# A change to a kernel

A Trainium2 kernel in raw Bass. Each change is traced through the code before it is run; then its result is given, and at the end why.

## The inputs

From the reference program:

~~~python
D_MODEL = 1024
BATCH = 1
SEQ = 1024
DEPTH = 1
GLA_HEADS = 4
GLA_DV = D_MODEL // GLA_HEADS
GLA_DK = GLA_DV // 2
GLA_RANK = 16
GLA_TAU = 16.0
GLA_CHUNK = 64
SWA_HD = 64
SWA_HEADS = D_MODEL // SWA_HD
SWA_KV_HEADS = 2
SWA_WINDOW = 128
ROPE_DIM = SWA_HD // 4
ROPE_THETA = 500000.0
D_FF = 2816
CONV_W = 3
N_BRANCH = 2
LN_EPS = 1e-5
RMS_EPS = 1e-6
ALPHA = (2.0 * DEPTH) ** 0.25
BETA = (8.0 * DEPTH) ** -0.25
N_MOD = 6
SPLITS = (
    GLA_HEADS * GLA_DK,
    GLA_HEADS * GLA_DK,
    GLA_HEADS * GLA_DV,
    GLA_HEADS * GLA_DV,
    GLA_RANK,
    SWA_HEADS * SWA_HD,
    SWA_KV_HEADS * SWA_HD,
    SWA_KV_HEADS * SWA_HD,
    N_BRANCH * D_MODEL,
)
D_IN = sum(SPLITS)
SPLIT_POINTS = tuple(int(v) for v in np.cumsum(SPLITS)[:-1])
_first_inputs = first_inputs
_narrow_inputs = first_inputs
DEPTH_2 = 2
GRID_W = 64
CTX_LEN = 256
N_EVEN = (DEPTH_2 + 1) // 2
N_ODD = DEPTH_2 // 2
NORM_EPS = 1e-6
ROPE_BASE = 10000.0
RET_HEADS = 8
RET_HD = 64
RWKV_HEADS = 8
def setup_inputs(seed=0):
    out = dict(first_inputs(seed))
    for name, value in second_inputs(seed + 1).items():
        if name != "x":
            out[name + "_2"] = value
    return out
def setup_inputs(seed=0):
    import zlib
    import numpy as np
    out = dict(_drawn_inputs(seed))
    spreads = {}
    factors = {}
    for name, (base, spread) in spreads.items():
        noise = np.random.default_rng([zlib.crc32(name.encode()), seed]).standard_normal(out[name].shape)
        drawn = base * np.exp(spread * noise) if base else spread * noise
        out[name] = __import__('jax').numpy.asarray(drawn.astype(out[name].dtype))
    for name, factor in factors.items():
        out[name] = (out[name] * factor).astype(out[name].dtype)
    return out
~~~

## The kernel

This version passes the check below. Parts that the changes do not touch are left out, as marked.

~~~python
import math
from collections import namedtuple
from contextlib import ExitStack, contextmanager
import numpy as np
import concourse.bass as bass
from concourse import mybir
F32 = mybir.dt.float32
I32 = mybir.dt.int32
U32 = mybir.dt.uint32
F32R = mybir.dt.float32r
ALU = mybir.AluOpType
ACT = mybir.ActivationFunctionType
AX_X = mybir.AxisListType.X
P = 128
D = 1024
KC = D // P
SEQ = 1024
NT = SEQ // P
CTX = 256
NTC = CTX // P
ALL = CTX + SEQ
NTA = ALL // P
D_FF = 2816
FC = D_FF // P
ALPHA = 2.0 ** 0.25
DMA = 16
# ... lines 27 to 30 left out
        def sb(label, shape, dt=F32):
            return mem.enter_context(nc.sbuf_tensor(f"{name}_{label}", shape, dt))
        def ps(label, shape=(P, 512), dt=F32):
            return mem.enter_context(nc.psum_tensor(f"{name}_{label}", list(shape), dt))
# ... lines 35 to 38 left out
def rows(start, n=P):
    return bass.ds(start, n)
def col_view(vec):
    return vec.rearrange("(k p) -> p k", p=P)
def ada_stage(nc, jobs):
    W = 512
    for n, (cs, w, b, out) in enumerate(jobs):
        M, N = len(cs), w.shape[1]
# ... lines 47 to 50 left out
            bias = sb("bias", [M, N])
# ... lines 52 to 107 left out
def gemm_stage(nc, name, hi, lo, kc, ntiles, w, out, width=512):
    N = w.shape[1]
# ... lines 110 to 119 left out
    with stage(nc, name, "w_even", "w_odd", "hi_done", "lo_done", "mm", "act_free", "dve_free", "out_even", "out_odd") as (block, s, sb, ps):
        w_buf = sb("w_buf", [P, 2, kc, width])
        w_hi = sb("w_hi", [P, 2, kc, width], F32R) if split else w_buf
        w_lo = sb("w_lo", [P, 2, kc, width], F32R) if split else None
        o_buf = sb("o_buf", [P, 2, ntiles, width])
        acc = [ps(f"acc{i}") for i in range(nb)]
        w_v = w.rearrange("(k p) n -> p k n", p=P)
        o_v = out.rearrange("(t p) n -> p t n", p=P)
        def strips(eng, body, behind=None):
# ... lines 129 to 150 left out
            def load(st, par, col, wd):
                if not isinstance(st, int) or st >= 2:
                    if split:
                        sp.wait_ge(s.lo_done, st - 1)
                    else:
                        sp.wait_ge(s.mm, (st - 1) * ntiles)
                sp.dma_start(w_buf[:, par, :, :wd], w_v[:, :, bass.ds(col, wd)]).then_inc((s.w_even, s.w_odd)[par], DMA)
# ... lines 158 to 176 left out
        def evacuate(eng, which, free):
            def body(st, par, col, wd):
                if not isinstance(st, int) or st >= 2:
                    eng.wait_ge(s.out_even if par == 0 else s.out_odd, (st - par) * (DMA // 2))
                for t in range(which, ntiles, 2):
                    bank = (par * ntiles + t) % nb
# ... lines 183 to 190 left out
        def _(act):
            act.sem_inc(s.act_free, nb // 2)
            def split_hi(st, par, col, wd):
                if split:
                    act.wait_ge((s.w_even, s.w_odd)[par], (st - par) * (DMA // 2) + DMA)
                    if not isinstance(st, int) or st >= 2:
                        act.wait_ge(s.mm, (st - 1) * ntiles)
                    act.activation(w_hi[:, par, :, :wd], w_buf[:, par, :, :wd], ACT.Copy).then_inc(s.hi_done, 1)
            strips(act, split_hi, evacuate(act, 0, s.act_free))
        @block.vector
        def _(dve):
            dve.sem_inc(s.dve_free, nb // 2)
            def split_lo(st, par, col, wd):
                if split:
                    dve.wait_ge(s.hi_done, st + 1)
                    dve.tensor_tensor(w_lo[:, par, :, :wd], w_buf[:, par, :, :wd], w_hi[:, par, :, :wd], ALU.subtract).then_inc(s.lo_done, 1)
            strips(dve, split_lo, evacuate(dve, 1, s.dve_free))
        @block.gpsimd
        def _(pool):
            def store(st, par, col, wd):
                pool.wait_ge(s.act_free, (st + 1) * half + nb // 2)
                pool.wait_ge(s.dve_free, (st + 1) * half + nb // 2)
                pool.dma_start(o_v[:, :, bass.ds(col, wd)], o_buf[:, par, :, :wd]).then_inc(
                    s.out_even if par == 0 else s.out_odd, DMA)
# ... lines 215 to 220 stand in the diff
    with stage(nc, name, "rows_in", "x_even", "x_odd", "r_even", "r_odd", "gated", "x_free", "chain", "xn", "turned", "ps_free", "var", "std", "kept_even", "kept_odd", "cols") as (block, s, sb, ps):
        x = sb("x", [P, 2, D])
        r = sb("r", [P, 2, D]) if res is not None else None
        gate_row = sb("gate_row", [P, D]) if res is not None else None
# ... lines 225 to 232 left out
        acc = [ps(f"acc{i}") for i in range(4)]
# ... lines 234 to 280 left out
            def store(i, par):
                if keeps:
                    pool.wait_ge(s.chain, 2 * i + par + 1)
                    pool.dma_start(keep[bass.ds(i * (2 * P) + par * P, P), :],
                                   (xn if final is not None else x)[:, par]).then_inc((s.kept_even, s.kept_odd)[par], DMA)
# ... lines 286 to 371 left out
C_Q, C_K, C_V, C_R, C_LR, C_QB, C_GA, C_GB = 0, 512, 1024, 2048, 3072, 3088, 4368, 5392
GH, GDK, GDV, CH = 4, 128, 256, 64
LN_END = (D // P) * P
def gla_tables():
    j, i = np.arange(P)[:, None], np.arange(P)[None, :]
    same = (j // CH) == (i // CH)
    prefix = (same & (j <= i)).astype(np.float32) / 16.0
# ... lines 379 to 387 stand in the diff
        blr = sb("blr", [1, 512])
        ones = sb("ones", [1, P])
# ... lines 390 to 398 left out
        e_cum = sb("e_cum", [P, 512])
# ... lines 400 to 409 left out
        sq = sb("sq", [P, GDV])
        ss = sb("ss", [P, GH])
# ... lines 412 to 417 stand in the diff
        pg = ps("pg", [P, 1024])
        po = ps("po", [P, GH, GDV])
        pl = ps("pl")
        @block.sync
        def _(sp):
            sp.dma_start(wlr[:], w_lr).then_inc(s.const, DMA)
            sp.dma_start(blr[:], b_lr.rearrange("(a n) -> a n", a=1)).then_inc(s.const, DMA)
            sp.dma_start(prefix[:], t_prefix).then_inc(s.const, DMA)
            sp.dma_start(suffix[:], t_suffix).then_inc(s.const, DMA)
            sp.dma_start(causal[:], t_causal).then_inc(s.const, DMA)
            for h in range(GH):
                sp.dma_start(g_row[:, h, :], norm_g.partition_broadcast(P)).then_inc(s.const, DMA)
            def load(i, par):
                if not isinstance(i, int):
                    sp.wait_ge(s.y, 2 * i + (par - 1))
# ... lines 433 to 438 stand in the diff
                load(i, 0)
# ... lines 440 to 448 stand in the diff
        @block.tensor
        def _(pe):
            pe.wait_ge(s.const, 9 * DMA)
            pe.wait_ge(s.init, 1)
            def turn(t, par):
                x = x_all[:, par]
                arrived(pe, t, par)
                pe.transpose(pl[:16, :P], x[:, C_LR:C_LR + 16], ident[:]).then_inc(s.lrT, 1)
                for h in range(GH):
                    pe.transpose(pq[:, h * P:(h + 1) * P], x[:, C_Q + h * P:C_Q + (h + 1) * P], ident[:])
                for h in range(GH):
                    op = pe.transpose(pk[:, h * P:(h + 1) * P], x[:, C_K + h * P:C_K + (h + 1) * P], ident[:])
                op.then_inc(s.turned, 1)
# ... lines 462 to 465 left out
            def attend(t, par, more):
# ... lines 467 to 504 left out
        def _(act):
# ... lines 506 to 508 left out
            def log_gate(t):
# ... lines 510 to 514 left out
                act.activation(za[:], za[:], ACT.Ln, bias=1.0).then_inc(s.ln1, 1)
            def body(t, par, more):
                act.wait_ge(s.gsum, t + 1)
                act.activation(e_cum[:], pg[:, :512], ACT.Exp)
                act.activation(e_suf[:], pg[:, 512:], ACT.Exp).then_inc(s.e_cum, 1)
                act.wait_ge(s.dmid, t + 1)
                act.activation(e_up[:], dmid[:], ACT.Exp)
                act.activation(e_dn[:], dmid[:], ACT.Exp, scale=-1.0).then_inc(s.e_mid, 1)
                if more:
                    low_rank(t + 1)
                arrived(act, t, par)
                if not isinstance(t, int) or t:
# ... lines 527 to 532 stand in the diff
                for h in range(GH):
                    act.activation(sq[:], po[:, h, :], ACT.Square, accum_out=ss[:, h:h + 1])
                    act.drain()
                act.sem_inc(s.sq, 1)
                act.wait_ge(s.var, t + 1)
                act.activation(rs[:], ss[:], ACT.Sqrt).then_inc(s.std, 1)
# ... lines 539 to 617 left out
SH, SHD, SKV = 16, 64, 2
NEG = -1.0e30
ROPE_F = 8
# ... lines 621 to 626 left out
def swa_tables():
# ... lines 628 to 630 left out
    mask = np.concatenate([prev, cur], 1).astype(np.float32)
    first = np.concatenate([np.full((P, P), NEG), cur], 1).astype(np.float32)
    freq = (500000.0 ** (-(np.arange(0, 16, 2, dtype=np.float32) / 16))).astype(np.float32)
    return mask, first, np.tile(freq, NT)[None, :]
def reduced_sine(dve, out, ang, turns, quarter):
# ... lines 636 to 645 left out
    dve.scalar_tensor_tensor(out, turns, -PI_3, out, ALU.mult, ALU.add)
    dve.drain()
    if quarter:
        dve.tensor_scalar(out, out, quarter * TWO_PI, None, ALU.add)
# ... lines 650 to 661 stand in the diff
        ang = sb("ang", [P, NT, ROPE_F])
        turns = sb("turns", [P, NT, ROPE_F])
# ... lines 664 to 670 stand in the diff
        qT = sb("qT", [P, 8, P])
        kT = sb("kT", [P, 2, 2, P])
        vv = sb("vv", [P, 2, P])
        sc = sb("sc", [P, 2, 4, 256])
# ... lines 675 to 842 stand in the diff
                dve.tensor_reduce(mx[:, hs].rearrange("p (b a) -> p a b", a=2), sc[:, g % 2].rearrange("p (a b) k -> p a b k", a=2), AX_X, ALU.max)
                dve.drain()
                dve.tensor_tensor(mx[:, hs], mx[:, hs], sink[:, hs], ALU.max)
                dve.drain()
                dve.tensor_scalar(nm[:, hs], mx[:, hs], -1.0, None, ALU.mult)
# ... lines 848 to 891 stand in the diff
        taps = sb("taps", [P, 4, 2 * FC])
        w_buf = sb("w_buf", [P, 2, KC, P])
        w_hi = sb("w_hi", [P, 2, 2, KC, P], F32R)
        w_lo = sb("w_lo", [P, 2, 2, KC, P], F32R)
        cv = sb("cv", [P, 2, SEQ])
        acc = [[ps(f"acc{i}{j}", [P, SEQ]) for j in range(2)] for i in range(2)]
        w_v = w_up.rearrange("(k p) n -> p k n", p=P)
        def strips(eng, body, behind):
# ... lines 900 to 938 left out
            def split_hi(j, par):
                act.wait_ge(s.w_in, j * (2 * DMA) + 2 * DMA)
                if not isinstance(j, int):
                    act.wait_ge(s.mm, (j - 1) * 2)
                act.activation(w_hi[:, par], w_buf[:], ACT.Copy).then_inc(s.hi_done, 1)
# ... lines 944 to 961 left out
            def split_lo(j, par):
                dve.wait_ge(s.hi_done, j + 1)
                dve.tensor_tensor(w_lo[:, par], w_buf[:], w_hi[:, par], ALU.subtract).then_inc(s.lo_done, 1)
# ... lines 965 to 978 left out
def turn_stage(nc, name, ident, parts, ntiles, hi, lo, gates=None):
# ... lines 980 to 984 left out
        acc = [ps(f"acc{i}") for i in range(4)]
# ... lines 986 to 988 left out
            def load(i, par):
                if not isinstance(i, int):
                    sp.wait_ge(s.turned, 4 * i + (2 * par - 2))
                t = rows(i * (2 * P) + par * P)
                for n in range(len(parts)):
                    sp.dma_start(x[:, par, n], parts[n][t, :]).then_inc((s.x_even, s.x_odd)[par], DMA)
                    if gates:
                        sp.dma_start(z[:, par, n], gates[n][t, :]).then_inc((s.x_even, s.x_odd)[par], DMA)
# ... lines 997 to 1037 left out
            def multiply(i, par):
                if gates:
                    dve.wait_ge(s.silu, 2 * i + par + 1)
                    dve.tensor_tensor(x[:, par], x[:, par], z[:, par], ALU.mult).then_inc(s.gated, 1)
# ... lines 1042 to 1056 left out
HN, HD = 8, 64
# ... lines 1058 to 1062 left out
    ang = np.concatenate([(t // 64).astype(np.float32)[:, None] * inv, (t % 64).astype(np.float32)[:, None] * inv], -1).astype(np.float32)
# ... lines 1064 to 1068 left out
    pos = np.arange(P, dtype=np.float32)
# ... lines 1070 to 1089 left out
        kv = sb("kv", [P, NTA, 2, 4, HD])
        run = sb("run", [P, 2, 2, 4, HD])
        qT = sb("qT", [P, 4, P])
        kT = sb("kT", [P, 4, P])
        qd = sb("qd", [P, 2, 2, 4, P])
        am = sb("am", [P, 2, 2, 4, P])
        sq = sb("sq", [P, HN, HD])
# ... lines 1097 to 1104 left out
        po = ps("po", [P, HN, HD])
        cur = sb("cur", [P, 2, 1024])
        st = sb("st", [P, 2, 2, 4, P])
# ... lines 1108 to 1140 left out
            def store(i, par):
                sp.wait_ge(s.y, 2 * i + par + 1)
                sp.dma_start(YB2[rows(i * (2 * P) + par * P), 0:512], y[:].rearrange("p h d -> p (h d)")).then_inc(s.stored, DMA)
# ... lines 1144 to 1346 left out
    before, behind = np.ones((P, NTA), np.float32), np.ones((P, NTA), np.float32)
    before[0, 0] = before[0, NTC] = 0.0
# ... lines 1349 to 1362 left out
        sq = sb("sq", [P, HN, HD])
# ... lines 1364 to 1370 left out
        pt = ps("pt", [P, 2, P])
        pl = [[ps(f"pl{i}{d}") for d in range(2)] for i in range(2)]
        def tiles(eng, body, ahead=None):
# ... lines 1374 to 1396 left out
            def load(i, par, which):
                for n in which:
                    off = (1, 0, 2)[n]
                    sp.dma_start(x[:, par, n], U2p[rows(i * (2 * P) + (par * P + off)), U_SHIFT:EVEN_IN]).then_inc(
                        (s.side_even, s.side_odd)[par] if n else (s.self_even, s.self_odd)[par], DMA)
# ... lines 1402 to 1430 left out
            def store(t, par, ahead):
                ahead()
                pool.wait_ge(s.k_done, t + 1)
                done = (s.stored_even, s.stored_odd)[par]
                pool.dma_start(PC[rows(t * P), 1024:1536], okk[:, par]).then_inc(done, DMA)
                pool.dma_start(PC[rows(t * P), 1536:], dots[:, par]).then_inc(done, DMA)
                pool.dma_start(PD[:, rows(t * P), :].rearrange("d p n -> p d n"), od[:, par].rearrange("p d a n -> p d (a n)")).then_inc(done, DMA)
# ... lines 1438 to 1531 left out
BASE = 16
# ... lines 1533 to 1536 left out
    sums = np.zeros((2, P, 3, P), np.float32)
# ... lines 1538 to 1542 left out
        before = (j < t) if d == 0 else (j > t)
# ... lines 1544 to 1569 left out
    def in_order(part):
        for at in range(-3, UNITS + 1):
            for what, ahead in PERIOD:
                n = at + ahead
                if 0 <= n < UNITS:
                    part(what, n, n // 2, n % 2)
# ... lines 1576 to 1588 left out
        sums = sb("sums", [P, 2, 3, P])
# ... lines 1590 to 1599 left out
        kT = sb("kT", [P, 4, P])
# ... lines 1601 to 1606 left out
        T = sb("T", [P, HN, P])
# ... lines 1608 to 1929 left out
        sq = sb("sq", [P, HN, HD])
        mean = sb("mean", [P, HN, 1])
        var = sb("var", [P, HN, 1])
# ... lines 1933 to 1964 left out
            def store(i, par):
                pool.wait_ge(s.y_done, 2 * i + par + 1)
                pool.dma_start(YB2[rows(i * (2 * P) + par * P), 512:1024], y[:, par]).then_inc((s.stored_even, s.stored_odd)[par], DMA)
# ... lines 1968 to 2026 left out
GRID_C, GRID_R = 64, 16
# ... lines 2028 to 2032 left out
    ang = (np.float32(2.0 * math.pi / SEQ) * np.arange(SEQ, dtype=np.float32)[:, None] * bands[None]).astype(np.float32)
# ... lines 2034 to 2043 left out
    before, behind = np.ones((P, NT), np.float32), np.ones((P, NT), np.float32)
    before[0, 0] = 0.0
# ... lines 2046 to 2060 left out
            def load(i, par):
                if not isinstance(i, int):
                    sp.wait_ge(s.y_done, 2 * i + (par - 1))
                for n in range(3):
                    sp.dma_start(x[:, par, n], U3p[rows(i * (2 * P) + (par * P + n)), 0:W]).then_inc((s.x_even, s.x_odd)[par], DMA)
# ... lines 2066 to 2113 left out
        ang = sb("ang", [64, SEQ])
        turns = sb("turns", [64, SEQ])
        arg = sb("arg", [64, SEQ])
# ... lines 2117 to 2203 left out
        acc = [[[ps(f"acc{i}{n}{r}") for r in range(2)] for n in range(2)] for i in range(2)]
# ... lines 2205 to 2267 left out
        acc = [[[ps(f"acc{i}{n}{r}") for r in range(2)] for n in range(2)] for i in range(2)]
# ... lines 2269 to 2377 left out
    lo = np.clip(q - WIN_C // 2, 0, GRID_C - WIN_C)
# ... lines 2379 to 2392 left out
        pt = ps("pt")
        acc = ps("acc")
# ... lines 2395 to 2421 left out
def na_stage(nc, ident, U3, KV3, BIAS, NA):
    NR = 2 * WIN_R - 1
    WK = WIN_R * GRID_C
    NK = WK + CTX
    NP_ = NK // P
    HP = HN // 2
# ... lines 2428 to 2432 left out
        kT = sb("kT", [P, HP * ALL])
        qT = sb("qT", [P, HP * SEQ + GRID_C])
        vc = sb("vc", [P, NTC, 512])
        vl = sb("vl", [P, 2 * NT, 512])
        bias = sb("bias", [P, HP * NR, GRID_C])
        qbd = sb("qbd", [P, 2, P])
        sc = sb("sc", [P, 2, NK])
        mx = sb("mx", [P, 2])
        sm = sb("sm", [P, 4])
        pT = sb("pT", [P, 2, NP_, P])
        y = sb("y", [P, NU, HD])
        pS = [ps(f"pS{i}", [P, 1024]) for i in range(2)]
# ... lines 2445 to 2602 left out
def tables():
    prefix, suffix, causal = gla_tables()
    mask, first, freq = swa_tables()
    rope, dist, q_pos, k_pos = retention_tables()
    sums, ends, pairs, level, eye16 = rwkv_tables()
# ... lines 2608 to 2631 left out
def split_pair(nc, name, tokens):
    with nc.sbuf_tensor(f"{name}_hi", [P, KC, tokens], F32R) as hi, nc.sbuf_tensor(f"{name}_lo", [P, KC, tokens], F32R) as lo:
        yield hi, lo
def program(nc, T):
    def scratch(name, *shape):
        return nc.dram_tensor(name, shape, F32, kind="Internal").ap()
# ... lines 2638 to 2644 stand in the diff
    PC, PD = scratch("PC", ALL, 3 * 512 + HN), scratch("PD", 2, ALL, 3 * 512)
    RW = scratch("RW", 2, ALL, 512)
    AD = [scratch(f"AD{d}", HN * NB * (BASE * P + BASE)) for d in range(2)]
    TD = [[scratch(f"TD{d}{k}", HN * NB * (BASE * P + BASE)) for k in range(2)] for d in range(2)]
# ... lines 2649 to 2660 left out
    with nc.sbuf_tensor("ident", [P, P], F32) as ident:
        start_stage(nc, ident, T["t_eye"], (U2p, U3p))
        ada_stage(nc, [([T["c"][0]], T["w_ada"][0], T["b_ada"][0], mod1)]
                  + [([T["c_2"][0], T["c_ctx_2"]], T["ada_w_2"][n], T["ada_b_2"][n], mod2[n]) for n in range(2)])
        with split_pair(nc, "h1", SEQ) as (hi, lo):
# ... lines 2666 to 2674 stand in the diff
        with nc.sbuf_tensor("fT", [P, FC, SEQ], F32) as fT:
            with split_pair(nc, "h2", SEQ) as (hi, lo):
                hT = fT[:, 0:KC, :]
# ... lines 2678 to 2722 left out
    arrays, T = {}, {}
# ... lines 2724 to 2726 left out
        T[name] = nc.dram_tensor(f"in_{name}", a.shape, mybir.dt.from_np(a.dtype), kind="ExternalInput").ap()
# ... lines 2728 to 2731 left out
~~~

## The check

Each version is built for the chip and then run in the instruction-level simulator with its race detector on. The run must end, and the outputs must be finite and agree with the reference within bounds. A version can fail by a data race, a semaphore race, a deadlock, NaN or inf, wrong values, a read of memory that it has not written, or a refusal by the build. The simulator fills memory that was never written with NaN and refuses most reads of bytes that still belong to an earlier tile. The race detector takes semaphore waits and drains, with what follows from them, as order. Queue order serves between TensorE's matmuls and transposes, except in the row-tile case below; on another engine it does not order a compute instruction's write after an earlier compute instruction's read, whatever the distance. It also counts as data races, when nothing orders them, two engines on one PSUM bank and 32-partition quadrant, reads included; two matmuls from different row tiles of one tiling mode into one bank and quadrant; and two Pool instructions in which different Q7 cores both read or both write the same 16 partitions, the cores being counted from each operand's start partition. A wait on an engine's compute instruction covers its earlier compute instructions. Most reads of SBUF or PSUM bytes last written under another tensor's name are refused, padding included.

## Change 1, to the kernel above

~~~diff
--- before.py
+++ after.py
@@ -215,6 +215,80 @@
             strips(pool, store)
             pool.wait_ge(s.out_even, DMA * ((total + 1) // 2))
             pool.wait_ge(s.out_odd, DMA * (total // 2))
+RAW = 4
+OUT = 4
+G_SIGNALS = ("g_hi", "g_lo", "g_mm", "g_act", "g_dve") + tuple(f"g_raw{i}" for i in range(RAW)) + tuple(f"g_out{i}" for i in range(OUT))
+def cut(start, stop, parts):
+    wd = -(-(stop - start) // parts // 4) * 4
+    return [(c, min(wd, stop - c)) for c in range(start, stop, wd)]
+def gemm_units(s, sb, ps, hi, lo, nt, w, out, strips):
+    width = max(wd for _, wd in strips)
+    raw = sb("g_raw", [P, RAW, width])
+    w_hi = sb("g_whi", [P, 2, KC, width], F32R)
+    w_lo = sb("g_wlo", [P, 2, KC, width], F32R)
+    o = sb("g_o", [P, OUT, width])
+    acc = [ps(f"g_acc{i}") for i in range(2)]
+    raw_in = (s.g_raw0, s.g_raw1, s.g_raw2, s.g_raw3)
+    stored = (s.g_out0, s.g_out1, s.g_out2, s.g_out3)
+    w_v = w.rearrange("(k p) n -> p k n", p=P)
+    chunks, units = len(strips) * KC, len(strips) * nt
+    def load(eng, c):
+        if c < chunks:
+            col, wd = strips[c // KC]
+            if c >= RAW:
+                eng.wait_ge(s.g_lo, c - RAW + 1)
+            eng.dma_start(raw[:, c % RAW, :wd], w_v[:, c % KC, col:col + wd]).then_inc(raw_in[c % RAW], DMA)
+    def split_hi(act, c):
+        st, k = c // KC, c % KC
+        if c < chunks:
+            wd = strips[st][1]
+            act.wait_ge(raw_in[c % RAW], (c // RAW + 1) * DMA)
+            if st >= 2 and k == 0:
+                act.wait_ge(s.g_mm, (st - 1) * nt)
+            act.activation(w_hi[:, st % 2, k, :wd], raw[:, c % RAW, :wd], ACT.Copy).then_inc(s.g_hi, 1)
+    def split_lo(dve, c):
+        st, k = c // KC, c % KC
+        if c < chunks:
+            wd = strips[st][1]
+            dve.wait_ge(s.g_hi, c + 1)
+            dve.tensor_tensor(w_lo[:, st % 2, k, :wd], raw[:, c % RAW, :wd], w_hi[:, st % 2, k, :wd], ALU.subtract).then_inc(s.g_lo, 1)
+    def multiply(pe, u):
+        st, t = u // nt, u % nt
+        wd, bank, tt = strips[st][1], acc[u % 2], slice(t * P, (t + 1) * P)
+        if t == 0:
+            pe.wait_ge(s.g_lo, (st + 1) * KC)
+        if u >= 2:
+            pe.wait_ge((s.g_act, s.g_dve)[u % 2], u // 2)
+        for k in range(KC):
+            pe.matmul(bank[:, :wd], hi[:, k, tt], w_hi[:, st % 2, k, :wd], start=k == 0, stop=False)
+            pe.matmul(bank[:, :wd], hi[:, k, tt], w_lo[:, st % 2, k, :wd], start=False, stop=False)
+            op = pe.matmul(bank[:, :wd], lo[:, k, tt], w_hi[:, st % 2, k, :wd], start=False, stop=k == KC - 1)
+        op.then_inc(s.g_mm, 1)
+    def freed(eng, u):
+        eng.wait_ge(s.g_mm, u + 1)
+        if u >= OUT:
+            eng.wait_ge(stored[u % OUT], u // OUT * DMA)
+    def evacuate_act(act, u):
+        if u % 2 == 0:
+            freed(act, u)
+            wd = strips[u // nt][1]
+            act.activation(o[:, u % OUT, :wd], acc[0][:, :wd], ACT.Copy).then_inc(s.g_act, 1)
+    def evacuate_dve(dve, u):
+        if u % 2 == 1:
+            freed(dve, u)
+            wd = strips[u // nt][1]
+            dve.tensor_copy(o[:, u % OUT, :wd], acc[1][:, :wd]).then_inc(s.g_dve, 1)
+    def store(eng, u):
+        col, wd = strips[u // nt]
+        eng.wait_ge((s.g_act, s.g_dve)[u % 2], u // 2 + 1)
+        eng.dma_start(out[rows(u % nt * P), col:col + wd], o[:, u % OUT, :wd]).then_inc(stored[u % OUT], DMA)
+    def landed(eng, u):
+        eng.wait_ge(stored[u % OUT], (u // OUT + 1) * DMA)
+    def all_landed(eng):
+        for u in range(units - OUT, units):
+            landed(eng, u)
+    return namedtuple("Units", "units load split_hi split_lo multiply evacuate_act evacuate_dve store landed all_landed")(
+        units, load, split_hi, split_lo, multiply, evacuate_act, evacuate_dve, store, landed, all_landed)
 def norm_stage(nc, name, ident, src, row0, ntiles, hT, tok0, norm=None, scale=None, shift=None, weight=None,
                res=None, gate=None, alpha=1.0, affine=None, keep=None, final=None, res_row0=0):
     eps2 = 1e-5 if norm == "ln" else 1e-6
@@ -379,9 +453,9 @@
     suffix = (same & (j > i)).astype(np.float32) / 16.0
     causal = np.tile((same & (j <= i)).astype(np.uint32), (1, GH))
     return prefix, suffix, causal
-def gla_stage(nc, ident, P1, w_lr, b_lr, norm_g, t_prefix, t_suffix, t_causal, YA):
+def gla_stage(nc, ident, P1, w_lr, b_lr, norm_g, t_prefix, t_suffix, t_causal, YB, Y1):
     with stage(nc, "gla", "const", "init", "x_even", "x_odd", "lrT", "lrT_c", "z", "abs", "ln1", "g", "turned", "gsum", "dmid",
-               "e_cum", "e_mid", "gla_ops", "scoresT", "masked", "kv", "state", "o_done", "sq", "var", "std", "e_gate", "y", "stored") as (block, s, sb, ps):
+               "e_cum", "e_mid", "gla_ops", "scoresT", "masked", "kv", "state", "o_done", "sq", "var", "std", "e_gate", "gb_even", "gb_odd", "b_gate", "b_free", "y", "stored") as (block, s, sb, ps):
         x_all = sb("x_all", [P, 2, C_QB])
         ga = sb("ga", [P, 2, D])
         wlr = sb("wlr", [16, 512])
@@ -412,6 +486,8 @@
         rs = sb("rs", [P, GH])
         eg = sb("eg", [P, 2, D])
         y = sb("y", [P, GH, GDV])
+        gb = sb("gb", [P, 2, D])
+        yb = sb("yb", [P, 2, D])
         pz = ps("pz")
         pq = ps("pq")
         pk = ps("pk")
@@ -433,6 +509,10 @@
                 tile = rows(i * (2 * P) + par * P)
                 sp.dma_start(x_all[:, par], P1[tile, 0:C_QB]).then_inc((s.x_even, s.x_odd)[par], DMA)
                 sp.dma_start(ga[:, par], P1[tile, C_GA:C_GB]).then_inc((s.x_even, s.x_odd)[par], DMA)
+                if not isinstance(i, int):
+                    sp.wait_ge(s.b_free, 2 * i + (par - 1))
+                sp.dma_start(gb[:, par], P1[tile, C_GB:C_GB + D]).then_inc((s.gb_even, s.gb_odd)[par], DMA)
+                sp.dma_start(yb[:, par], YB[tile, :]).then_inc((s.gb_even, s.gb_odd)[par], DMA)
             load(0, 0)
             load(0, 1)
             with sp.Fori(1, NT // 2) as i:
@@ -440,9 +520,18 @@
                 load(i, 1)
         @block.gpsimd
         def _(pool):
-            with pool.Fori(0, NT) as i:
-                pool.wait_ge(s.y, i + 1)
-                pool.dma_start(YA[rows(i * P), :], y[:].rearrange("p h v -> p (h v)")).then_inc(s.stored, DMA)
+            with pool.Fori(0, NT // 2) as i:
+                for par in range(2):
+                    t = 2 * i + par
+                    pool.wait_ge(s.b_gate, t + 1)
+                    pool.tensor_tensor(yb[:, par], yb[:, par], gb[:, par], ALU.mult)
+                    pool.drain()
+                    pool.wait_ge(s.y, t + 1)
+                    yf = y[:].rearrange("p h v -> p (h v)")
+                    pool.tensor_tensor(yf, yf, yb[:, par], ALU.add)
+                    pool.drain()
+                    pool.sem_inc(s.b_free, 1)
+                    pool.dma_start(Y1[rows(i * (2 * P) + par * P), :], yf).then_inc(s.stored, DMA)
             pool.wait_ge(s.stored, NT * DMA)
         def arrived(eng, t, par):
             eng.wait_ge((s.x_even, s.x_odd)[par], (t - par) * DMA + 2 * DMA)
@@ -527,6 +616,8 @@
                     act.wait_ge(s.y, t)
                 act.activation(eg[:, 0], x_all[:, par, C_R:C_R + D], ACT.Sigmoid)
                 act.activation(eg[:, 1], ga[:, par], ACT.Sigmoid).then_inc(s.e_gate, 1)
+                act.wait_ge((s.gb_even, s.gb_odd)[par], (t - par) * DMA + 2 * DMA)
+                act.activation(gb[:, par], gb[:, par], ACT.Sigmoid).then_inc(s.b_gate, 1)
                 if more:
                     log_gate(t + 1)
                 act.wait_ge(s.o_done, t + 1)
@@ -650,12 +741,16 @@
         dve.drain()
     dve.tensor_scalar(out, out, PI_LIM, -PI_LIM, ALU.min, ALU.max)
     dve.drain()
-def swa_stage(nc, ident, P1, pos, sinks, t_mask, t_first, t_freq, YA, Y1):
-    with stage(nc, "swa", "const", "init", "arg", "table", "x_even", "x_odd", "g_even", "g_odd", "roped", "turned", "qkT", "scores", "s_done", "s_free",
-               "neg_max", "probs", "p_turned", "p_copied", "p_free", "pv", "e_gate", "y", "stored") as (block, s, sb, ps):
+QB_STRIPS = 3
+IN_STRIPS = cut(C_QB, C_GA, QB_STRIPS) + cut(C_GA, C_GB + D, 4) + cut(0, C_QB, 7)
+SWA_STEPS = 11
+SWA_FROM = QB_STRIPS * NT
+def in_swa_stage(nc, ident, hi, lo, w_in, P1, pos, sinks, t_mask, t_first, t_freq, YB):
+    with stage(nc, "g_in", "const", "init", "arg", "table", "x_even", "x_odd", "roped", "turned", "qkT", "scores", "s_free",
+               "neg_max", "probs", "p_turned", "p_copied", "pv", "y", "stored", *G_SIGNALS) as (block, s, sb, ps):
+        G = 4
+        gemm = gemm_units(s, sb, ps, hi, lo, NT, w_in, P1, IN_STRIPS)
         x = sb("x", [P, 2, 1280])
-        gb = sb("gb", [P, 2, D])
-        ya = sb("ya", [P, 2, D])
         pos_i = sb("pos_i", [P, NT], I32)
         pos_f = sb("pos_f", [P, NT, 1])
         freq = sb("freq", [P, NT, ROPE_F])
@@ -664,7 +759,7 @@
         arg = sb("arg", [P, 2, NT, 1, ROPE_F])
         cs = sb("cs", [P, 2, NT, 1, ROPE_F])
         mask = sb("mask", [P, 1, 256])
-        mask_even = sb("mask_even", [P, 1, 256])
+        mask_first = sb("mask_first", [P, 1, 256])
         sink = sb("sink", [P, SH])
         rope = sb("rope", [P, 4, 18, ROPE_F])
         kdup = sb("kdup", [P, 2, 2, SHD])
@@ -675,168 +770,191 @@
         mx = sb("mx", [P, SH])
         nm = sb("nm", [P, SH])
         dsink = sb("dsink", [P, SH])
-        esink = sb("esink", [P, 2, SH])
-        sums = sb("sums", [P, 2, SH])
+        esink = sb("esink", [P, SH])
+        sums = sb("sums", [P, SH])
         rden = sb("rden", [P, SH, 1])
         pT = sb("pT", [P, 2, 8, P])
-        eg = sb("eg", [P, D])
         y = sb("y", [P, SH, SHD])
         pt = ps("pt", [P, 8, P])
-        pS = [ps(f"pS{i}", [P, 4, 256]) for i in range(2)]
+        pS = ps("pS", [P, 4, 256])
         po = ps("po", [P, SH, SHD])
-        G = 4
+        def in_order(unit, step):
+            for u in range(gemm.units):
+                unit(u)
+                v = u - SWA_FROM
+                if 0 <= v < NT * SWA_STEPS:
+                    step(v // SWA_STEPS, v % SWA_STEPS)
         @block.sync
         def _(sp):
-            sp.dma_start(pos_i[:], pos.rearrange("(t p) -> p t", p=P), allow_slow_non_contiguous=True).then_inc(s.const, DMA)
-            sp.dma_start(freq[:], t_freq[0].partition_broadcast(P).rearrange("p (t f) -> p t f", f=ROPE_F)).then_inc(s.const, DMA)
-            sp.dma_start(mask[:, 0], t_mask).then_inc(s.const, DMA)
-            sp.dma_start(mask_even[:, 0], t_first).then_inc(s.const, DMA)
-            sp.dma_start(sink[:], sinks.partition_broadcast(P)).then_inc(s.const, DMA)
-            def load(i, par):
-                tile = rows(i * (2 * P) + par * P)
-                if not isinstance(i, int):
-                    sp.wait_ge(s.qkT, 2 * i + (par - 1))
-                sp.dma_start(x[:, par], P1[tile, C_QB:C_GA]).then_inc((s.x_even, s.x_odd)[par], DMA)
-                if not isinstance(i, int):
-                    sp.wait_ge(s.y, 2 * i + (par - 1))
-                sp.dma_start(gb[:, par], P1[tile, C_GB:C_GB + D]).then_inc((s.g_even, s.g_odd)[par], DMA)
-                sp.dma_start(ya[:, par], YA[tile, :]).then_inc((s.g_even, s.g_odd)[par], DMA)
-            load(0, 0)
-            load(0, 1)
-            with sp.Fori(1, NT // 2) as i:
-                load(i, 0)
-                load(i, 1)
+            def load_x(t):
+                if t >= 2:
+                    sp.wait_ge(s.qkT, t - 1)
+                for st in range(QB_STRIPS):
+                    gemm.landed(sp, st * NT + t)
+                sp.dma_start(x[:, t % 2], P1[rows(t * P), C_QB:C_GA]).then_inc((s.x_even, s.x_odd)[t % 2], DMA)
+            def unit(u):
+                gemm.load(sp, u + KC + RAW)
+                if u == SWA_FROM - 4:
+                    load_x(0)
+            def step(t, n):
+                if t == 0 and n == 0:
+                    load_x(1)
+                if n == 1 and t + 2 < NT:
+                    load_x(t + 2)
+            for c in range(KC + RAW):
+                gemm.load(sp, c)
+            in_order(unit, step)
         @block.gpsimd
         def _(pool):
-            with pool.Fori(0, NT) as i:
-                pool.wait_ge(s.y, i + 1)
-                pool.dma_start(Y1[rows(i * P), :], y[:].rearrange("p h d -> p (h d)")).then_inc(s.stored, DMA)
+            pool.dma_start(pos_i[:], pos.rearrange("(t p) -> p t", p=P), allow_slow_non_contiguous=True).then_inc(s.const, DMA)
+            pool.dma_start(freq[:], t_freq[0].partition_broadcast(P).rearrange("p (t f) -> p t f", f=ROPE_F)).then_inc(s.const, DMA)
+            pool.dma_start(mask[:, 0], t_mask).then_inc(s.const, DMA)
+            pool.dma_start(mask_first[:, 0], t_first).then_inc(s.const, DMA)
+            pool.dma_start(sink[:], sinks.partition_broadcast(P)).then_inc(s.const, DMA)
+            def unit(u):
+                gemm.store(pool, u)
+            def step(t, n):
+                if n == SWA_STEPS - 1:
+                    pool.wait_ge(s.y, t + 1)
+                    pool.dma_start(YB[rows(t * P), :], y[:].rearrange("p h d -> p (h d)")).then_inc(s.stored, DMA)
+            in_order(unit, step)
             pool.wait_ge(s.stored, NT * DMA)
+            gemm.all_landed(pool)
         @block.tensor
         def _(pe):
-            pe.wait_ge(s.init, 1)
-            def turn(t, par):
-                pe.wait_ge(s.roped, t + 1)
-                if not isinstance(t, int) or t:
-                    pe.wait_ge(s.p_copied, t * G)
-                for c in range(8):
-                    pe.transpose(pt[:, c, :], x[:, par, c * P:(c + 1) * P], ident[:])
-                for c in range(2):
-                    op = pe.transpose(pS[1][:, c, :P], kdup[:, c].rearrange("p a d -> p (a d)"), ident[:])
-                op.then_inc(s.turned, 1)
-            def score(t, par, g):
-                pe.wait_ge(s.s_free, t * G + g + 1)
+            def score(t, g):
+                if t or g:
+                    pe.wait_ge(s.s_free, t * G + g)
                 for h in range(4):
                     hd, base, slot = 4 * g + h, (h % 2) * SHD, (h % 2) * 2 + h // 2
-                    for side, kp in ((0, 1 - par), (1, par)):
-                        op = pe.matmul(pS[g % 2][:, slot, side * P:(side + 1) * P], qT[base:base + SHD, hd // 2, :],
+                    for side, kp in ((0, 1 - t % 2), (1, t % 2)):
+                        op = pe.matmul(pS[:, slot, side * P:(side + 1) * P], qT[base:base + SHD, hd // 2, :],
                                        kT[base:base + SHD, kp, hd // 8, :], start=True, stop=True)
                 op.then_inc(s.scores, 1)
-            def attend(t, par):
-                pe.wait_ge(s.qkT, t + 1)
-                score(t, par, 0)
-                score(t, par, 1)
-                for q in range(G):
-                    pe.wait_ge(s.probs, t * G + q + 1)
-                    if q:
-                        pe.wait_ge(s.p_copied, t * G + q)
+            def turn_p(t, q):
+                pe.wait_ge(s.probs, t * G + q + 1)
+                if q:
+                    pe.wait_ge(s.p_copied, t * G + q)
+                for c in range(8):
+                    op = pe.transpose(pt[:, c, :], sc[:, q % 2, c // 2, (c % 2) * P:(c % 2 + 1) * P], ident[:])
+                op.then_inc(s.p_turned, 1)
+            def weigh(t, q):
+                pe.wait_ge(s.p_copied, t * G + q + 1)
+                if q == 0 and t:
+                    pe.wait_ge(s.y, t)
+                for h in range(4):
+                    hd = 4 * q + h
+                    kv, slot = hd // 8, (h % 2) * 2 + h // 2
+                    pe.matmul(po[:, hd, :], pT[:, q % 2, 2 * slot, :], vv[:, 1 - t % 2, kv * SHD:(kv + 1) * SHD], start=True, stop=False)
+                    op = pe.matmul(po[:, hd, :], pT[:, q % 2, 2 * slot + 1, :], vv[:, t % 2, kv * SHD:(kv + 1) * SHD], start=False, stop=True)
+                op.then_inc(s.pv, 1)
+            def step(t, n):
+                if n == 0:
+                    pe.wait_ge(s.roped, t + 1)
+                    if t:
+                        pe.wait_ge(s.p_copied, t * G)
+                        pe.wait_ge(s.s_free, t * G)
                     for c in range(8):
-                        op = pe.transpose(pt[:, c, :], sc[:, q % 2, c // 2, (c % 2) * P:(c % 2 + 1) * P], ident[:])
-                    op.then_inc(s.p_turned, 1)
-                    if q + 2 < G:
-                        score(t, par, q + 2)
-                    pe.wait_ge(s.p_copied, t * G + q + 1)
-                    if q == 0:
-                        if not isinstance(t, int) or t:
-                            pe.wait_ge(s.y, t)
-                    for h in range(4):
-                        hd = 4 * q + h
-                        kv = hd // 8
-                        slot = (h % 2) * 2 + h // 2
-                        pe.matmul(po[:, hd, :], pT[:, q % 2, 2 * slot, :], vv[:, 1 - par, kv * SHD:(kv + 1) * SHD], start=True, stop=False)
-                        op = pe.matmul(po[:, hd, :], pT[:, q % 2, 2 * slot + 1, :], vv[:, par, kv * SHD:(kv + 1) * SHD], start=False, stop=True)
-                    op.then_inc(s.pv, 1)
-            turn(0, 0)
-            attend(0, 0)
-            turn(1, 1)
-            attend(1, 1)
-            with pe.Fori(1, NT // 2) as i:
-                for par in range(2):
-                    turn(2 * i + par, par)
-                    attend(2 * i + par, par)
+                        pe.transpose(pt[:, c, :], x[:, t % 2, c * P:(c + 1) * P], ident[:])
+                    for c in range(2):
+                        op = pe.transpose(pS[:, c, :P], kdup[:, c].rearrange("p a d -> p (a d)"), ident[:])
+                    op.then_inc(s.turned, 1)
+                if n == 1:
+                    pe.wait_ge(s.qkT, t + 1)
+                    score(t, 0)
+                if n == 2:
+                    score(t, 1)
+                if n in (3, 5, 7, 9):
+                    turn_p(t, (n - 3) // 2)
+                if n in (4, 6, 8, 10):
+                    weigh(t, (n - 4) // 2)
+                if n in (4, 6):
+                    score(t, n // 2)
+            def unit(u):
+                if u == 0:
+                    pe.wait_ge(s.init, 1)
+                gemm.multiply(pe, u)
+            in_order(unit, step)
         @block.scalar
         def _(act):
-            act.wait_ge(s.arg, 1)
-            act.activation(cs[:], arg[:], ACT.Sin).then_inc(s.table, 1)
-            with act.Fori(0, NT // 2) as i:
-                for par in range(2):
-                    t = 2 * i + par
+            def expose(t, g):
+                act.wait_ge(s.neg_max, t * G + g + 1)
+                if t and g == 0:
+                    act.wait_ge(s.y, t)
+                for h in range(4):
+                    hd, slot = 4 * g + h, (h % 2) * 2 + h // 2
+                    act.activation(sc[:, g % 2, slot, :], sc[:, g % 2, slot, :], ACT.Exp, bias=nm[:, hd:hd + 1], accum_out=sums[:, hd:hd + 1])
+                act.activation(esink[:, 4 * g:4 * g + 4], dsink[:, 4 * g:4 * g + 4], ACT.Exp)
+                act.drain()
+                act.sem_inc(s.probs, 1)
+            def copy_p(t, q):
+                act.wait_ge(s.p_turned, t * G + q + 1)
+                if t or q >= 2:
+                    act.wait_ge(s.pv, t * G + q - 1)
+                act.activation(pT[:, q % 2], pt[:], ACT.Copy).then_inc(s.p_copied, 1)
+            def step(t, n):
+                if n == 0:
                     act.wait_ge(s.turned, t + 1)
-                    act.activation(vv[:, par, :], x[:, par, D + P:D + 2 * P], ACT.Copy)
+                    if t:
+                        act.wait_ge(s.pv, t * G)
+                    act.activation(vv[:, t % 2, :], x[:, t % 2, D + P:D + 2 * P], ACT.Copy)
                     act.activation(qT[:], pt[:], ACT.Copy)
-                    act.activation(kT[:, par], pS[1][:, 0:2, :P], ACT.Copy)
+                    act.activation(kT[:, t % 2], pS[:, 0:2, :P], ACT.Copy)
                     act.drain()
                     act.sem_inc(s.qkT, 1)
-                    for g in range(G + 1):
-                        if g:
-                            q = g - 1
-                            act.wait_ge(s.p_turned, t * G + q + 1)
-                            if q >= 2:
-                                act.wait_ge(s.pv, t * G + q - 1)
-                            act.activation(pT[:, q % 2], pt[:], ACT.Copy).then_inc(s.p_copied, 1)
-                        if g < G:
-                            act.wait_ge(s.neg_max, t * G + g + 1)
-                            for h in range(4):
-                                hd, slot = 4 * g + h, (h % 2) * 2 + h // 2
-                                act.activation(sc[:, g % 2, slot, :], sc[:, g % 2, slot, :], ACT.Exp, bias=nm[:, hd:hd + 1], accum_out=sums[:, par, hd:hd + 1])
-                            act.activation(esink[:, par, 4 * g:4 * g + 4], dsink[:, 4 * g:4 * g + 4], ACT.Exp)
-                            act.drain()
-                            act.sem_inc(s.probs, 1)
-                    act.wait_ge((s.g_even, s.g_odd)[par], (i + 1) * (2 * DMA))
-                    act.wait_ge(s.y, t)
-                    act.activation(eg[:], gb[:, par], ACT.Sigmoid).then_inc(s.e_gate, 1)
+                if n in (3, 5, 7, 9):
+                    copy_p(t, (n - 3) // 2)
+                if n in (2, 3, 5, 7):
+                    expose(t, n // 2 if n > 2 else 0)
+            def unit(u):
+                if u == SWA_FROM - 2:
+                    act.wait_ge(s.arg, 1)
+                    act.activation(cs[:], arg[:], ACT.Sin).then_inc(s.table, 1)
+                gemm.split_hi(act, u + KC)
+                gemm.evacuate_act(act, u)
+            for c in range(KC):
+                gemm.split_hi(act, c)
+            in_order(unit, step)
         @block.vector
         def _(dve):
             dve.memset(kT[:], 0.0)
             dve.memset(vv[:], 0.0)
             dve.drain()
             dve.sem_inc(s.init, 1)
-            dve.sem_inc(s.s_free, 2)
-            dve.wait_ge(s.const, 5 * DMA)
-            dve.tensor_copy(pos_f[:, :, 0], pos_i[:])
-            dve.drain()
-            dve.tensor_tensor(ang[:], freq[:], pos_f[:].broadcast_to([P, NT, ROPE_F]), ALU.mult)
-            dve.drain()
-            reduced_sine(dve, arg[:, 0, :, 0, :], ang[:], turns[:], 0.25)
-            reduced_sine(dve, arg[:, 1, :, 0, :], ang[:], turns[:], 0.0)
-            dve.sem_inc(s.arg, 1)
-            dve.wait_ge(s.table, 1)
-            def rope_block(t, par):
-                dve.wait_ge((s.x_even, s.x_odd)[par], (t - par) * (DMA // 2) + DMA)
+            def angles():
+                dve.wait_ge(s.const, 5 * DMA)
+                dve.tensor_copy(pos_f[:, :, 0], pos_i[:])
+                dve.drain()
+                dve.tensor_tensor(ang[:], freq[:], pos_f[:].broadcast_to([P, NT, ROPE_F]), ALU.mult)
+                dve.drain()
+                reduced_sine(dve, arg[:, 0, :, 0, :], ang[:], turns[:], 0.25)
+                reduced_sine(dve, arg[:, 1, :, 0, :], ang[:], turns[:], 0.0)
+                dve.sem_inc(s.arg, 1)
+            def rope_block(t):
+                par = t % 2
+                dve.wait_ge((s.x_even, s.x_odd)[par], (t // 2 + 1) * DMA)
                 heads = x[:, par, :18 * SHD].rearrange("p (h d) -> p h d", d=SHD)
                 a, b = heads[:, :, 0:ROPE_F], heads[:, :, ROPE_F:2 * ROPE_F]
-                cos, sin = (cs[:, c, bass.ds(t, 1), 0, :].broadcast_to([P, 18, ROPE_F]) for c in range(2))
+                cos, sin = (cs[:, c, t:t + 1, 0, :].broadcast_to([P, 18, ROPE_F]) for c in range(2))
                 for n, (u, w) in enumerate(((a, cos), (b, sin), (b, cos), (a, sin))):
                     dve.tensor_tensor(rope[:, n], u, w, ALU.mult)
                 dve.drain()
                 dve.tensor_tensor(a, rope[:, 0], rope[:, 1], ALU.subtract)
                 dve.tensor_tensor(b, rope[:, 2], rope[:, 3], ALU.add)
                 dve.drain()
-                if not isinstance(t, int) or t:
+                if t:
                     dve.wait_ge(s.turned, t)
                 for c in range(2):
                     for r in range(2):
                         dve.tensor_copy(kdup[:, c, r, :], x[:, par, D + c * SHD:D + (c + 1) * SHD])
                 dve.drain()
                 dve.sem_inc(s.roped, 1)
-            def scores(t, par, g):
+            def scores(t, g):
                 dve.wait_ge(s.scores, t * G + g + 1)
-                if g >= 2:
+                if t or g >= 2:
                     dve.wait_ge(s.p_turned, t * G + g - 1)
-                elif not isinstance(t, int) or t:
-                    dve.wait_ge(s.p_turned, t * G + g - 1)
-                mk = (mask_even if par == 0 else mask)[:].broadcast_to([P, 4, 256])
-                dve.scalar_tensor_tensor(sc[:, g % 2], pS[g % 2][:], SHD ** -0.5, mk, ALU.mult, ALU.add)
+                mk = (mask if t else mask_first)[:].broadcast_to([P, 4, 256])
+                dve.scalar_tensor_tensor(sc[:, g % 2], pS[:], SHD ** -0.5, mk, ALU.mult, ALU.add)
                 dve.drain()
                 dve.sem_inc(s.s_free, 1)
                 hs = slice(4 * g, 4 * g + 4)
@@ -848,44 +966,35 @@
                 dve.tensor_tensor(dsink[:, hs], sink[:, hs], mx[:, hs], ALU.subtract)
                 dve.drain()
                 dve.sem_inc(s.neg_max, 1)
-            def output(t, par):
-                dve.wait_ge(s.e_gate, t + 1)
-                dve.tensor_tensor(rden[:, :, 0], sums[:, par], esink[:, par], ALU.add)
-                dve.drain()
-                dve.reciprocal(rden[:], rden[:])
-                dve.drain()
-                dve.wait_ge(s.pv, t * G + G)
-                if not isinstance(t, int) or t:
-                    dve.wait_ge(s.stored, t * DMA)
-                dve.tensor_tensor(y[:], po[:], rden[:].broadcast_to([P, SH, SHD]), ALU.mult)
-                dve.drain()
-                yf = y[:].rearrange("p h d -> p (h d)")
-                dve.tensor_tensor(yf, yf, eg[:], ALU.mult)
-                dve.drain()
-                dve.wait_ge((s.g_even, s.g_odd)[par], (t - par) * DMA + 2 * DMA)
-                dve.tensor_tensor(yf, yf, ya[:, par], ALU.add)
-                dve.drain()
-                dve.sem_inc(s.y, 1)
-            def block_step(t, par, before=True, behind=True):
-                scores(t, par, 0)
-                if before:
-                    output(t - 1, 1 - par)
-                scores(t, par, 1)
-                scores(t, par, 2)
-                scores(t, par, 3)
-                if behind:
-                    rope_block(t + 1, 1 - par)
-            rope_block(0, 0)
-            block_step(0, 0, before=False)
-            dve.tensor_copy(mask_even[:], mask[:])
-            dve.drain()
-            block_step(1, 1)
-            with dve.Fori(1, NT // 2 - 1) as i:
-                for par in range(2):
-                    block_step(2 * i + par, par)
-            block_step(NT - 2, 0)
-            block_step(NT - 1, 1, behind=False)
-            output(NT - 1, 1)
+            def step(t, n):
+                if n in (1, 2):
+                    scores(t, n - 1)
+                if n in (4, 6):
+                    scores(t, n // 2)
+                if n == 8 and t + 1 < NT:
+                    rope_block(t + 1)
+                if n == SWA_STEPS - 1:
+                    dve.tensor_tensor(rden[:, :, 0], sums[:], esink[:], ALU.add)
+                    dve.drain()
+                    dve.reciprocal(rden[:], rden[:])
+                    dve.drain()
+                    dve.wait_ge(s.pv, t * G + G)
+                    if t:
+                        dve.wait_ge(s.stored, t * DMA)
+                    dve.tensor_tensor(y[:], po[:], rden[:].broadcast_to([P, SH, SHD]), ALU.mult)
+                    dve.drain()
+                    dve.sem_inc(s.y, 1)
+            def unit(u):
+                if u == KC:
+                    angles()
+                if u == SWA_FROM - 1:
+                    dve.wait_ge(s.table, 1)
+                    rope_block(0)
+                gemm.split_lo(dve, u + KC)
+                gemm.evacuate_dve(dve, u)
+            for c in range(KC):
+                gemm.split_lo(dve, c)
+            in_order(unit, step)
 def ffn_up_stage(nc, ident, hi, lo, w_up, conv_w, conv_b, fT):
     with stage(nc, "up", "taps_in", "taps_T", "taps", "w_in", "hi_done", "lo_done", "mm", "act_c", "conv", "gelu", "ps_free") as (block, s, sb, ps):
         raw = sb("raw", [2 * FC, 4, P])
@@ -2638,7 +2747,7 @@
     mod1 = scratch("mod1", 1, 6 * D)
     mod2 = scratch("mod2", 2, 2, 3 * D)
     P1 = scratch("P1", SEQ, T["w_in"].shape[2])
-    YA, Y1, O1, X1, D1, X2 = (scratch(n, SEQ, D) for n in ("YA", "Y1", "O1", "X1", "D1", "X2"))
+    YB, Y1, O1, X1, D1, X2 = (scratch(n, SEQ, D) for n in ("YB", "Y1", "O1", "X1", "D1", "X2"))
     U2p = scratch("U2p", ALL + 2, EVEN_IN)
     U2 = U2p[1:ALL + 1, :]
     YB2, O2 = scratch("YB2", ALL, D), scratch("O2", ALL, D)
@@ -2666,9 +2775,8 @@
             with nc.sbuf_tensor("h1T", [P, KC, SEQ], F32) as hT:
                 norm_stage(nc, "n1", ident, x, 0, NT, hT, 0, norm="ln", scale=part1(1), shift=part1(0))
                 split_stage(nc, "h1s", hT, hi, lo, KC)
-            gemm_stage(nc, "g_in", hi, lo, KC, NT, T["w_in"][0], P1)
-        gla_stage(nc, ident, P1, T["gla_w_lr"][0], T["gla_b_lr"][0], T["gla_norm_g"][0], T["t_prefix"], T["t_suffix"], T["t_causal"], YA)
-        swa_stage(nc, ident, P1, T["positions"][0], T["swa_sinks"][0], T["t_mask"], T["t_first"], T["t_freq"], YA, Y1)
+            in_swa_stage(nc, ident, hi, lo, T["w_in"][0], P1, T["positions"][0], T["swa_sinks"][0], T["t_mask"], T["t_first"], T["t_freq"], YB)
+        gla_stage(nc, ident, P1, T["gla_w_lr"][0], T["gla_b_lr"][0], T["gla_norm_g"][0], T["t_prefix"], T["t_suffix"], T["t_causal"], YB, Y1)
         with split_pair(nc, "y1", SEQ) as (hi, lo):
             turn_stage(nc, "turn1", ident, [Y1], NT, hi, lo)
             gemm_stage(nc, "g_o", hi, lo, KC, NT, T["w_o"][0], O1)
~~~

### Trace

1. Hunks in order.
 - `gemm_units`: 4 raw slots, `w_hi`/`w_lo` double strips, 4 output slots, 2 PSUM accumulators, the `G_SIGNALS`.
 - `gla_stage`: new `gb`, `yb`; semaphores `gb_even/odd`, `b_gate`, `b_free`; SP loads two more tiles per step; Pool multiplies and adds before storing `Y1`; ACT applies a sigmoid to `gb`.
 - `in_swa_stage` replaces `swa_stage`: unrolled units and steps, one `pS`, single `sums`/`esink`, `mask_first`, output `YB`.
 - `program`: `YA` becomes `YB`; the attention runs first, inside `split_pair`.

2. Strips. `cut(3088,4368,3)` gives 428, 428, 424; `cut(4368,6416,4)` gives four of 512; `cut(0,3088,7)` gives six of 444 and one of 424. That is 14 strips covering all 6416 columns, each at most 512 fp32. Units = 112, chunks = 112, SWA_FROM = 24, and 8*11 = 88 steps end exactly at unit 111. No step is lost.

3. Space. PSUM: two `g_acc`, two banks each for `pt`, `pS`, `po`: exactly 8. SBUF: hi/lo 64 KiB, gemm 80 KiB, attention about 45 KiB, ident 0.5 KiB: about 190 KiB of roughly 208. `h1T` is closed before the stage. Fits.

4. Gemm ring. Load c waits `g_lo >= c-3`, so chunk c-4 was subtracted, and the subtraction followed `g_hi`, so both readers of the raw slot are done. Each `raw_in` has one DMA in flight. For strip 2, k=0, ACT waits `g_mm >= 8`; later k follow on ACT; DVE's `w_lo` write waits `g_hi`, which carries the same order. PE unit 2 waits `g_act >= 1`, unit 3 `g_dve >= 1`. Output slot u%4 waits `stored >= u//4*16`, so unit 4 waits 16. One store per semaphore is in flight, so `landed` counts cannot be met by mixed increments. Closed.

5. Could prefetch block? At unit u ACT splits chunk u+8; at a strip start the wait is `g_mm >= u`, units 0..u-1, already past. SP at u loads chunk u+12, waiting for chunk u+8, which DVE splits in its own unit u. `load_x(0)` at SP unit 20 sits behind chunk 32, which waits `g_lo >= 29`: DVE reaches that at unit 20. `rope_block(0)` blocks DVE only at unit 23, after that. It also needs `table`: ACT emits it at unit 22 after `arg`, made at DVE unit 8. `load_x(0)` needs units 0, 8, 16 stored, all earlier. No cycle.

6. Step chain of one tile. n=0: PE turns after `roped`; ACT copies, `qkT`. n=1: score 0, DVE `scores(t,0)`. n=2: score 1 after `s_free >= 4t+1`; ACT exposes 0. n=3: turn 0, copy 0, expose 1. n=4: weigh 0, score 2 (`s_free >= 4t+2`). n=5: turn 1, copy 1, expose 2. n=6: weigh 1, score 3. n=7: turn 2, copy 2, expose 3. n=8 to 10 finish. Each wait names the same step or an earlier one, on an engine whose unit part comes first. Pool at n=10 waits `y`, which DVE makes at the same step. It runs through.

7. Attention buffers. `pS`: the transposes at n=0 wait `s_free >= 4t`; score g waits `4t+g`; ACT's read of `pS` precedes `qkT`. Score matmuls use row tiles at 0 and 64; slots are 0,1 for even h (first bank) and 2,3 for odd h (second bank), so row tiles never share a bank. `pt` waits `p_copied`. `po` waits `y >= t`. For `sc`, `scores(t,0)` waits `p_turned >= 4t-1`, which is turn (t-1,2), the slot's last reader. `pT` copy q waits `pv >= 4t+q-1`, the weigh two back. `vv`, `kT`, `qT` wait `pv >= 4t`. Before tile 0 the other halves of `kT` and `vv` are zeroed, PE having waited `init`; `mask_first` supplies NEG. `load_x(t+2)` waits `qkT >= t+1`, behind all readers of that `x` half. Closed.

8. Suspicion: at n=10 DVE runs `dve.tensor_tensor(rden[:, :, 0], sums[:], esink[:], ALU.add)` before `wait_ge(s.pv, ...)`; the old `e_gate` wait is gone. Is ACT's expose(t,3), at n=7, ordered first? The unit part of DVE's same trip runs before the step: `split_lo(u+8)` waits `g_hi >= u+9`, which ACT signals in its unit u, after its step n=7 and that step's drain. At t=0, u=34, chunk 42 exists; at t=6, u=100, chunk 108 exists. At t=7, u=111 chunk 119 does not, but 111 is odd, so `evacuate_dve` waits `g_mm >= 112`; PE's unit 111 follows `turn_p(7,3)` at u=110, which waited `probs >= 32`. Ordered for every tile.

9. The reverse: ACT's next write of `sums` and `esink` waits `y >= t`, after DVE's drained read. `nm` and `dsink` of group 0 are rewritten after `p_turned >= 4t-1`, behind the `probs` of the earlier exposes; group 3 waits `p_turned >= 4t+2`. The old doubled copies are not needed.

10. `x` and `y` stores: DVE waits `stored >= 16t` before rewriting `y`; Pool waits all eight at the end, and `all_landed` covers units 108..111, the last on each semaphore. `P1` and `YB` are complete before `gla_stage`.

11. `gla_stage`. Per tile 32 on `gb_even/odd`; ACT waits 32 at t=0, 1 and 64 at t=2, 3. Reload of tile t waits `b_free >= t-1`, that is tile t-2 used, after ACT's and Pool's accesses and Pool's drain. Pool reads `yb` after `b_gate`, which carries ACT's wait covering both loads. Pool's operands are all SBUF, starting at partition 0, so each Q7 core keeps its own partitions, and drains stand between dependent instructions. The add follows `s.y`; the DMA follows the drain.

12. DVE's next write of `y` is in left-out lines; formerly the store was the only outside reader, signalled by `stored`, and the Pool add precedes that store. Could ACT or SP stall? SP at tile t+1 waits `s.y >= t` and `b_free >= t`; both follow from tile t-1, whose Pool work needs nothing of t+1. No cycle. The value is gated GLA plus sigmoid(gb)*attention, as before.

13. Constants now travel on Pool's queue: five DMAs, `const` 80, same dtypes. The Sin write of `cs` precedes `table`.

14. Weighing: no fault was found on the printed lines. The riskiest new access is DVE's read of `sums` and `esink`, closed by `split_lo`'s `g_hi` wait and, at the last tile, by the `g_mm` wait of unit 111. The residue is in left-out GLA lines. The forecast is a pass.

Verdict before the run: it passes the check (chance of passing: 82 in 100).

### Result

The version passed the check. It also gave the right result on a Trainium2 chip.

## Why change 1 passed

A near version deadlocked:

~~~text
DeadlockException: Deadlock detected!
simulate(): machine quiescent with 15 timeline(s) still parked — deadlock:
  Core 0: ACT waits for DVE, DVE waits for ACT.
  The program has branches, so an instruction said to be still to come may never run.
  Core 0: ACT is stuck at I-5369 (Activation, kernel.py:886): g_in_neg_max (Sem111) is 2 and must be >= 3. DVE I-6258 (Drain, just before kernel.py:254) would add 1, but comes 10 instructions after I-6246, where DVE is stuck; 29 more instructions would add to it.
[cut]
~~~

From that version to this one:

~~~diff
--- before.py
+++ after.py
@@ -906,5 +906,5 @@
                     copy_p(t, (n - 3) // 2)
                 if n in (2, 3, 5, 7):
-                    expose(t, (0, 1, 1, 2, 2, 2, 3, 3)[n] - (n == 2))
+                    expose(t, n // 2 if n > 2 else 0)
             def unit(u):
                 if u == SWA_FROM - 2:
~~~

ACT, DVE and PE are each unrolled in one fixed order by `in_order`, a gemm unit then an attention step, so a step that waits for work placed later on another engine can close a cycle. The easiest place is `expose`, which waits `s.neg_max` at `t * G + g + 1`; DVE raises it in `scores` at n = 1, 2, 4 and 6.

The line `expose(t, n // 2 if n > 2 else 0)` gives groups 0, 1, 2, 3 at n = 2, 3, 5, 7, each after its DVE step. The near line gives 0, 2, 2, 3. At n = 3 of tile 0 it asks for group 2, so ACT needs `neg_max` 3 while DVE has given 2, as the message says. `scores(0, 2)` stands at n = 4, after DVE's gemm part of unit 28, where `split_lo` takes chunk 36 and waits `g_hi` >= 37. ACT has signalled 36 by unit 27 and stands in that unit's step. DVE's wait is likely this one; the part of the message printed here names only ACT's semaphore.

The rule comes from the code, and the message confirms the cycle: a wait must be met by work that does not lie behind the waiting engine's own later signals. Every other chained wait follows the same order.

The trace in hindsight. The forecast was right. Step 6 decided it: it lists expose 0, 1, 2, 3 at n = 2, 3, 5, 7 and pairs each wait with an earlier or equal step. Step 5 adds the prefetch order, and step 8 uses the same `g_hi` link that likely holds DVE in the near version. 

Step 12 rested on left-out lines for the claim that the store was formerly the only outside reader of `y`. The pass settles that doubt for the simulator: no race was reported on the Pool add. The correct output on a chip is a separate result.

To carry over. When stages are merged into one unrolled order across engines, check for each step which engine's step raises the awaited count, and whether that engine must first pass a wait on the waiting engine's later work.
